# A change to a kernel

A Trainium2 kernel in Tile. Each change is traced through the code before it is run; then its result is given, and at the end why.

## The inputs

From the reference program:

~~~python
D_MODEL = 1024
BATCH = 1
SEQ = 1024
DEPTH = 2
DEC_BATCH = 8
DEC_SEQ = 8
PAST_LEN = 512
PAGE_SIZE = 128
N_META = 16
N_A_LAYERS = DEPTH // 2
N_B_LAYERS = DEPTH - N_A_LAYERS
H_A = 8
DK_A = D_MODEL // (2 * H_A)
DV_A = D_MODEL // H_A
CHUNK_A = 64
GATE_CAP = 15.0
H_B = 16
DH_B = D_MODEL // H_B
Q_BLOCK = 128
D_FF = -(-8 * D_MODEL // (3 * 256)) * 256
EPS = 1e-6
kernel_name = 'fox_mlstm_yoco_step'
_drawn_inputs = setup_inputs
def setup_inputs(seed: int = 0) -> dict:
    key = jax.random.key(seed)
    ks = jax.random.split(key, 32)
    f32 = jnp.float32
    n_pages = PAST_LEN // PAGE_SIZE
    n_phys = (DEC_BATCH * n_pages * 5) // 4
    HK, HV, HD = H_A * DK_A, H_A * DV_A, H_B * DH_B
    def nrm(k, shape, scale=1.0):
        return jax.random.normal(k, shape, f32) * scale
    def gain(k, shape):
        return 1.0 + 0.05 * jax.random.normal(k, shape, f32)
    page_table = jax.random.permutation(ks[8], n_phys)[:DEC_BATCH * n_pages].reshape(DEC_BATCH, n_pages).astype(jnp.int32)
    return {
        'x_prompt': nrm(ks[0], (BATCH, SEQ, D_MODEL)),
        'x_sample': nrm(ks[1], (DEC_BATCH, DEC_SEQ, D_MODEL)),
        'state_C': nrm(ks[2], (N_A_LAYERS, DEC_BATCH, H_A, DK_A, DV_A), 0.5),
        'state_n': nrm(ks[3], (N_A_LAYERS, DEC_BATCH, H_A, DK_A), 0.5),
        'state_m': nrm(ks[4], (N_A_LAYERS, DEC_BATCH, H_A)),
        'cache_k': nrm(ks[5], (n_phys, PAGE_SIZE, H_B, DH_B)),
        'cache_v': nrm(ks[6], (n_phys, PAGE_SIZE, H_B, DH_B)),
        'cache_logf': jax.nn.log_sigmoid(3.0 + nrm(ks[7], (n_phys, PAGE_SIZE, H_B))),
        'page_table': page_table,
        'meta_tokens': nrm(ks[9], (N_META, D_MODEL)),
        'norm_a': gain(ks[10], (N_A_LAYERS, D_MODEL)),
        'w_in_a': nrm(ks[11], (N_A_LAYERS, D_MODEL, 2 * HK + 2 * HV + 2 * H_A), D_MODEL ** -0.5),
        'b_ig_a': nrm(ks[12], (N_A_LAYERS, H_A), 0.5),
        'b_fg_a': 3.0 + nrm(ks[13], (N_A_LAYERS, H_A), 0.5),
        'mh_norm_a': gain(ks[14], (N_A_LAYERS, H_A, DV_A)),
        'w_out_a': nrm(ks[15], (N_A_LAYERS, HV, D_MODEL), HV ** -0.5),
        'norm_kv': gain(ks[16], (D_MODEL,)),
        'w_kvf': nrm(ks[17], (D_MODEL, 2 * HD + H_B), D_MODEL ** -0.5),
        'b_fg_b': 3.0 + nrm(ks[18], (H_B,), 0.5),
        'k_norm_b': gain(ks[19], (DH_B,)),
        'norm_b': gain(ks[20], (N_B_LAYERS, D_MODEL)),
        'w_qo_b': nrm(ks[21], (N_B_LAYERS, D_MODEL, HD + D_MODEL), D_MODEL ** -0.5),
        'q_norm_b': gain(ks[22], (N_B_LAYERS, DH_B)),
        'w_out_b': nrm(ks[23], (N_B_LAYERS, HD, D_MODEL), HD ** -0.5),
        'norm_ffn': gain(ks[24], (DEPTH, D_MODEL)),
        'w_gate_up': nrm(ks[25], (DEPTH, D_MODEL, 2 * D_FF), D_MODEL ** -0.5),
        'w_down': nrm(ks[26], (DEPTH, D_FF, D_MODEL), D_FF ** -0.5),
        'norm_final': gain(ks[27], (D_MODEL,)),
    }
def setup_inputs(seed=0):
    import zlib
    import numpy as np
    out = dict(_drawn_inputs(seed))
    spreads = {}
    factors = {'cache_logf': 2.945, 'norm_b': 8.0, 'q_norm_b': 8.0}
    for name, (base, spread) in spreads.items():
        noise = np.random.default_rng([zlib.crc32(name.encode()), seed]).standard_normal(out[name].shape)
        drawn = base * np.exp(spread * noise) if base else spread * noise
        out[name] = __import__('jax').numpy.asarray(drawn.astype(out[name].dtype))
    for name, factor in factors.items():
        out[name] = (out[name] * factor).astype(out[name].dtype)
    return out
~~~

## The kernel

This version passes the check below. Parts that the changes do not touch are left out, as marked.

~~~python
from contextlib import ExitStack
from itertools import chain
import concourse.bass as bass
import concourse.tile as tile
from concourse import mybir
from concourse.masks import make_identity
F32 = mybir.dt.float32
F32R = mybir.dt.float32r
I32 = mybir.dt.int32
AF = mybir.ActivationFunctionType
ALU = mybir.AluOpType
AX = mybir.AxisListType
# ... lines 13 to 16 left out
KT = D // P
# ... lines 18 to 31 left out
HA, DK, DV = 8, 64, 128
# ... lines 33 to 141 left out
class Net:
    def __init__(self, ctx, tc, I, O):
        self.ctx, self.tc, self.nc, self.I, self.O = ctx, tc, tc.nc, I, O
        self.n = 0
    def pool(self, name, bufs=1, **kw):
# ... lines 147 to 152 left out
    def mm3(self, ps, sh, sl, mh, ml, first, last):
# ... lines 154 to 156 left out
        mm(ps, sl, mh, start=False, stop=last)
    def consts(self):
        nc, I = self.nc, self.I
# ... lines 160 to 180 left out
    def gains(self, rows):
        nc, I = self.nc, self.I
        for at, src, n in (
            (G_F, I["norm_ffn"].rearrange("l d -> (l d)"), 16), (G_KV, I["norm_kv"], 8), (G_B, I["norm_b"][0], 8),
            (G_FIN, I["norm_final"], 8), (G_MH, I["mh_norm_a"][0].rearrange("h d -> (h d)"), 8),
        ):
            nc.gpsimd.dma_start(rows[at - G_F : at - G_F + n, :], src.rearrange("(k p) -> k p", p=P))
# ... lines 188 to 254 left out
    def tm_proj(self, pieces, g, pp, tag, bufs, evac, then=None, parts=()):
# ... lines 256 to 258 left out
        at = [(w, k) for w, a, b in zip(parts, ks, ks[1:]) for k in range(b - a)]
# ... lines 260 to 361 left out
    def run(self):
        nc, tc, I, O, ctx = self.nc, self.tc, self.I, self.O, self.ctx
        self.consts()
        self.hD = self.dram.tile([P, KT, T], F32, name="hD")
        self.slots = None
        self.Q, self.owed = [], []
        cy, cb = ExitStack(), ExitStack()
        with ExitStack() as c1:
# ... lines 370 to 373 left out
            with ExitStack() as c2:
# ... lines 375 to 378 left out
                H = [vt[:, KT * a : KT * b].rearrange("p (k n) -> p k n", k=KT) for a, b in self.cols.TS]
# ... lines 380 to 393 left out
            H = [self.H[:, :, a:b] for a, b in self.cols.TS]
# ... lines 395 to 409 left out
    def mlp(self, H, raws, w, l, heads=None, cb=None):
# ... lines 411 to 415 left out
        with self.pool(self.uid("nsp")) as sp, self.pool(self.uid("npp"), bufs=2, space=PSUM) as pn:
            self.ny = lambda nm: sp.tile([P, 2, SL], F32, name=nm, tag="ny", bufs=3)
# ... lines 418 to 425 left out
            slots = {x: wp.tile([P, KT * P], F32 if x < 2 else F32R, name=self.uid("slot"))
                     for x in (range(10) if cb else (*range(2, 10), 0, 1))}
            turned = ExitStack()
            with ExitStack() as c:
# ... lines 430 to 466 left out
                def unit(t, m, x):
                    ps = pp.tile([P, 512], F32, name=self.uid("pops"), tag="po")
                    if not heads and (t, m) == (0, 0):
                        (wh, wl), (xh, xl) = ws[m], self.X[t]
                        seq = [(wh, y, k) for k in range(KT) for y in (xh, xl)] + [(wl, xh, k) for k in range(KT)]
                        for i, (a, b, k) in enumerate(seq):
                            nc.tensor.matmul(ps[:, :SL], a[:, k], b[:, k], start=i == 0, stop=i == len(seq) - 1)
# ... lines 474 to 551 left out
            with cw if not cb else ExitStack(), turned:
                each = lambda t, m, x: self.add_sq(H, t, m, sp, x, KT - 4)
                if cb:
                    self.ffn(H, l, weights, order, TA, pn, pair, each, self.first_weights)
# ... lines 556 to 565 left out
def values_a(self, v, kp, gates, w_in, c3):
    nc, I = self.nc, self.I
# ... lines 568 to 573 left out
    with ExitStack() as cw, self.pool("ppA0", bufs=4, space=PSUM) as pp:
# ... lines 575 to 685 left out
        for i in range(NT + LAG):
# ... lines 687 to 689 left out
            if i == 0:
# ... lines 691 to 694 left out
                self.gains(rows)
# ... lines 696 to 749 left out
        after = None
# ... lines 751 to 782 left out
def phase_a(self, vt):
    nc, I, O = self.nc, self.I, self.O
# ... lines 785 to 789 left out
    with ExitStack() as c3:
# ... lines 791 to 804 left out
        self.woD, self.held = [], []
# ... lines 806 to 858 left out
        def heads(pp, tag, op=None, some=None):
            ready, used = [], []
            todo = [(t, h) for t in (0, 1, 2) for h in left[t]][:some]
            def ahead():
                if todo:
                    t, h = todo.pop(0)
                    og = op(self.uid("ogc")) if callable(op) else op.pop(0)
                    nc.gpsimd.dma_start(og[:, : TG[t][1] - TG[t][0]], ogD[h, :, TG[t][0] : TG[t][1]])
                    ready.append(og)
            def gate(t):
                if not left[t]:
                    return False
                while todo and (len(ready) < 3 if callable(op) else op):
                    ahead()
# ... lines 873 to 887 left out
    nc, I = self.nc, self.I
# ... lines 889 to 913 left out
    nc, I, O = self.nc, self.I, self.O
# ... lines 915 to 1027 left out
def recurrence(self, kp, rec, v, qkD, fill, gate):
    nc, I, O = self.nc, self.I, self.O
# ... lines 1030 to 1038 left out
    with ExitStack() as cr, self.pool("recAp", bufs=2, space=PSUM) as pp:
# ... lines 1040 to 1045 left out
        with self.pool("sampA") as sp:
# ... lines 1047 to 1062 left out
            ahead = r0.tile([P, HA, P], F32, name="eb2", tag="eb", bufs=2)
            nc.gpsimd.dma_start(ahead, eD[:, TT[2][0] : TT[2][1]].partition_broadcast(P))
            self.first_states(R, sp, pp, v, wcS, bm, f, self.decay_steps(1, N, tm, cap), N)
        with self.pool("rec2") as sets[2], self.pool("rec1", bufs=2) as rp, self.pool("rec3") as sets[0]:
            R, N = N, self.chunk_load(2, sets[2], *args, eb=ahead, loaded=True)
# ... lines 1068 to 1167 left out
    nc, I = self.nc, self.I
# ... lines 1169 to 1238 left out
        to, of = slice(a * 64, a * 64 + 64), slice(64 - a * 64, 128 - a * 64)
# ... lines 1240 to 1266 left out
    at, qw = R["eb"], R["qw"]
# ... lines 1268 to 1407 left out
def gate_head(self, t, h, v, og, pp, tag, ahead):
# ... lines 1409 to 1420 left out
    (nc.gpsimd if ahead else nc.vector).tensor_tensor(out=lo, in0=og[:, :n], in1=hi.bitcast(F32), op=ALU.subtract)
@_add(Net)
def ffn(self, H, l, weights, order, TA, pn, pair, each, early, end=None):
    nc, I = self.nc, self.I
# ... lines 1425 to 1433 left out
    with self.pool(f"ffn{l}") as fp, self.pool(f"ffnp{l}", space=PSUM) as pp:
# ... lines 1435 to 1549 left out
        runs = (((0, 1), range(7)),) if each else (((0, 1), range(5)), ((0,), (5, 6)), ((1,), (5, 6)))
        seq = [(hs, r, g) for hs, rs in runs for r in rs for g in groups]
        items = [(i, h) for i, (hs, _, _) in enumerate(seq) for h in hs]
        hraw, hpart, wraw, wpart = {}, {}, {}, {}
        def h_load(y):
            if y < len(items):
                i, h = items[y]
                _, z, c = seq[i]
                m = len(c)
                hraw[y] = (spare if each and y % 4 == 3 and y > 8 else self.ny(f"hr{l}_{y}"))[:, :m]
                nc.gpsimd.dma_start(hraw[y], hB[h, rounds[z][1]][:, c[0] : c[-1] + 1])
        def h_split(y):
# ... lines 1562 to 1565 left out
            h_load(y + (4 if each and y > 8 else 3))
            if each and y == 8:
                h_load(12)
        view = lambda y, m: y[:, : m * 512].rearrange("p (k n) -> p k n", k=m)
        def w_load(i):
            if i < len(seq):
                _, z, c = seq[i]
# ... lines 1573 to 1575 left out
        def w_split(i):
            if i < len(seq):
# ... lines 1578 to 1625 left out
            y = next(made, len(sums))
            sum_make(y)
            sum_load(y + 2)
        u.do("m7")
        weights.split_sums(1, 0)
        weights.sums(2)
        u.do("m5")
        weights.split(2, 0)
        weights.split_sums(2, 1)
        u.do("m4")
        weights.split(2, 1)
        u.do("m6", "m3")
        weights.split_sums(2, 0)
        for h in range(2):
            u.turns(h)
        with order:
            for x in range(2, NF):
                more = x + 1 < NF
                if more:
                    weights.sums(x + 1)
                if x + 2 < NF:
                    weights.load(x + 2)
                u = Unit(x)
                if not more:
                    w_load(2)
                    w_load(0)
                    w_load(1)
                next_sum()
                u.do("m1")
                next_sum()
                u.do("m2")
                if more:
                    weights.split(x + 1, 0)
                else:
                    w_split(0)
                    w_load(3)
                next_sum()
                u.do("m6")
                if not more:
                    h_split(0)
                    h_split(1)
                u.do("m7", "m5")
                if more:
                    weights.split_sums(x + 1, 1)
                u.do("m4")
                if more:
                    weights.split(x + 1, 1)
                else:
                    w_split(1)
                    w_load(4)
                    h_split(2)
                    h_split(3)
                if x == NF - 2:
                    for y in range(3):
                        h_load(y)
                u.do("m3")
                if more:
                    weights.split_sums(x + 1, 0)
                if u.odd:
                    for h in range(2):
                        u.turns(h)
            steps, acc, pend = iter(()), {}, []
            self.slot = (len(seq) - 4) % 4
            def ends(t):
                nonlocal steps
                steps = chain(steps, end(fp, pp, t))
            norms = {}
            def norm(t, step):
                if step == 0:
                    norms[t] = self.root(t, pn)
                elif step == 1:
                    self.diag(norms[t])
                else:
                    r = self.sums[t][0] if t < 2 else self.nr
                    self.spread(norms[t], r)
                    self.Q += self.norm_jobs(H, t, None, r, pn if t == 1 else None)
            beside = {}
            tail = None if each else Tail(self, fp, bank, pn, fs0[:, 1024:])
            if each:
                for z, t in ((4, 0), (6, 1)):
# ... lines 1706 to 1712 stand in the diff
            def square(t, m):
                if each:
                    each(t, m, count[t])
                    count[t] += 1
                elif t > 1:
                    tail.square(t, m)
            home = [((2, 0),), ((2, 2), (0, 0)), ((0, 2), (0, 4)), ((0, 6), (2, 4)), ((2, 6), (1, 0)), ((1, 2), (1, 4)),
                    ((1, 6), (3, 0)), ((3, 2), (3, 4)), ((3, 6),)]
            at = 4
            for i, (hs, z, c) in enumerate(seq if each else seq[:-2]):
                lead, last = c == groups[0], c == groups[-1]
                fresh = lead and z not in (1, 4, 6)
                wh, wl = wpart.pop(i)
                nk = wh.shape[1]
                def ahead(i=i):
                    nonlocal at
                    w_split(i + 2)
                    while at < len(items) and items[at][0] == i + 2:
                        h_split(at)
                        at += 1
# ... lines 1733 to 1738 stand in the diff
                for m, h in [(m, h) for h in hs for m in range(4)] if apart else [(m, h) for m in range(4) for h in hs]:
                    ms = slice(m * P, m * P + P)
                    ah, al = hpart[i, h]
                    if fresh:
                        acc[m, h] = bank("dps") if m < 3 or len(hs) < 2 else pn.tile(
                            [P, 512], F32, name=self.uid("dps"), tag="n")
                    o = acc[m, h][:, :SL]
                    for k in range(nk):
                        for x, (p, q) in enumerate(((wh, ah), (wh, al), (wl, ah))):
                            nc.tensor.matmul(o, p[:, k, ms], q[:, k], start=fresh and k == x == 0,
                                             stop=last and k == nk - 1 and x == 2, skip_group_check=True)
                    step = beside.get((i, m, h))
                    if step and step[1] == 0:
                        norm(*step)
                    if last:
                        for t, y in goes[z]:
                            s = 2 * h + t - 1
                            add(H[s][:, 4 * y + m], H[s][:, 4 * y + m], o)
                        if z in whole:
                            t, y = whole[z]
                            if apart:
                                square(2 * h + t - 1, 4 * y + m)
                                if m == 3:
                                    s = 2 * h + t - 1
                                    nc.scalar.dma_start(self.hL[:, :, TS[s][0] : TS[s][1]], H[s])
                            else:
                                pend.append(lambda s=2 * h + t - 1, m=4 * y + m: square(s, m))
                    if step and step[1]:
                        norm(*step)
                if last:
                    ahead()
                if last and z == 4 and not each:
# ... lines 1771 to 1780 stand in the diff
                    nc.gpsimd.dma_start(H[y][:, k : k + 2], self.hL[:, k : k + 2, TS[y][0] : TS[y][1]])
                next(steps, None)
                if each and z == 5:
                    tick(99 if c == groups[-2] else 3.3 if i > 30 else 0)
                if not last:
                    for _ in range(3):
                        if pend:
                            pend.pop(0)()
            while pend:
                pend.pop(0)()
            for _ in steps:
                pass
            if each:
                self.first_values(H, pp, pn, lambda: norm(1, 2))
            else:
                tail.finish(acc, [(wpart[i], hpart[i, 1]) for i in range(len(seq) - 2, len(seq))])
class Tail:
    def __init__(self, net, fp, bank, pn, place):
        self.net, self.bank, self.pn = net, bank, pn
        self.TT, self.TS = net.cols.TT, net.cols.TS
        self.at = self.TT[DONE[3][0]][0]
        self.sum = place[:, : net.cols.T - self.at]
        self.last = net.slots[0][:, : net.cols.T - self.at]
        self.tmp = [net.nr, fp.tile([P, net.cols.SL], F32, name="tq")]
        self.r = fp.tile([P, 2, 3], F32, name="tr")
        self.turns, self.owed, self.seen = 0, [], set()
    def settle(self):
        while self.owed:
            self.owed.pop()()
    def square(self, t, m, a=None, b=None, keep=False):
        nc = self.net.nc
        a, b = a or max(self.TS[t][0], self.at), b or self.TS[t][1]
        src, s = self.net.H[:, m, a:b], self.sum[:, a - self.at : b - self.at]
        first = t not in self.seen
        self.seen.add(t)
        self.turns += 1
        x = s if first else self.last[:, a - self.at : b - self.at] if keep else self.tmp[self.turns % 2][:, : b - a]
        nc.scalar.activation(x, src, AF.Square)
        self.settle()
        if not first and not keep:
            self.owed.append(lambda: nc.vector.tensor_tensor(out=s, in0=s, in1=x, op=ALU.add))
        return x
    def gains(self):
        net = self.net
        self.settle()
        for k in range(4, KT):
            x = net.H[:, k, self.at :]
            net.nc.scalar.activation(x, x, AF.Copy, scale=net.gain[:, G_FIN + k : G_FIN + k + 1])
    def turn(self, ps, i, k):
        self.net.nc.tensor.transpose(ps[:, k % 4 * P : k % 4 * P + P], self.net.H[:, k, slice(*self.TT[i])], self.net.ident)
    def second(self):
        nc = self.net.nc
        nc.vector.memset(self.last[:, : self.TS[3][0] - self.at], 0.0)
        self.hi = [self.bank("fin"), self.bank("fin"), self.pn.tile([P, 512], F32, name=self.net.uid("fin"), tag="n")]
        for ps, i in zip(self.hi, DONE[3]):
            for k in range(4, KT):
                self.turn(ps, i, k)
    def inverse(self, xs, ps, parts, behind):
        net, r = self.net, self.r
        nc = net.nc
        for x in xs:
            for j, s in enumerate(parts):
                nc.tensor.matmul(ps[:, x : x + 1], s[:, x * P : x * P + P], net.ones[:, :1], start=j == 0,
                                 stop=j == len(parts) - 1)
        behind()
        nc.scalar.activation(r[:, 0], ps[:, :3], AF.Sqrt, scale=1.0 / D, bias=net.eps)
        nc.vector.reciprocal(r[:, 1], r[:, 0])
    def out(self, x, lo, hi):
        net, i = self.net, DONE[3][x]
        nc, rr = net.nc, self.r[:, 1, x : x + 1]
        y = net.H[:, x, :D]
        nc.scalar.activation(y[:, 512:], hi, AF.Copy, scale=rr)
        nc.vector.scalar_tensor_tensor(out=y[:, :512], in0=lo, scalar=rr, in1=net.sq[:, :512], op0=ALU.mult, op1=ALU.mult)
        (nc.scalar if x == 2 else nc.sync).dma_start(net.O["y_prompt"][0, (i - 1) * P : i * P], y)
    def finish(self, acc, groups):
        net = self.net
        nc, H = net.nc, net.H
        for m in range(4):
            o = acc[m, 1][:, : net.cols.SL]
            todo = [(p[:, k, m * P : m * P + P], q[:, k]) for (wh, wl), (ah, al) in groups
                    for k in range(wh.shape[1]) for p, q in ((wh, ah), (wh, al), (wl, ah))]
            for j, (p, q) in enumerate(todo):
                nc.tensor.matmul(o, p, q, start=False, stop=j == len(todo) - 1, skip_group_check=True)
# ... lines 1864 to 1869 stand in the diff
            for k in ks:
                self.turn(lo[x], DONE[3][x], k)
        sums = (self.sum, self.last)
        self.inverse((0, 1, 2), ps, sums, lambda: [self.turn(p, i, 3) for p, i in zip(lo, DONE[3])])
        for x in range(3):
            self.out(x, lo[x], self.hi[x])
@_add(Net)
def final(self, t, fp, pools):
    nc, O = self.nc, self.O
    TT, T0 = self.cols.TT, self.cols.T0
    pp, pn = pools
    gr = self.sq[:, :D]
    if t == 0:
        nc.scalar.dma_start(gr, self.I["norm_final"].partition_broadcast(P))
    def turn(t0, t1, ps):
        for g in range(2):
            ps.append(pn.tile([P, 512], F32, name=self.uid("fin"), tag="n"))
            for k in range(4):
                nc.tensor.transpose(ps[g][: t1 - t0, k * P : k * P + P], self.H[:, 4 * g + k, t0:t1], self.ident)
    as_out = lambda g, a: a.rearrange("p (k n) -> p k n", k=out[g].shape[1])
    for i in DONE[t]:
        t0, t1 = TT[i]
        L = t1 - t0
        ps = []
        turn(t0, t1, ps)
        yield
        r = fp.tile([P, 4], F32, name=self.uid("fr"), tag="fr", bufs=3)[:L]
        if i == 0:
            out = [self.H[:L, :, :64], self.H[:L, :4, T0 : T0 + P]]
        else:
            out = [self.H[:L, 4 * g : 4 * g + 4, t0:t1] for g in range(2)]
        for g in range(2):
            nc.scalar.activation(out[g], as_out(g, ps[g][:L]), AF.Square, accum_out=r[:, g : g + 1])
        nc.vector.tensor_tensor(out=r[:, 2:3], in0=r[:, 0:1], in1=r[:, 1:2], op=ALU.add)
        nc.scalar.activation(r[:, 2:3], r[:, 2:3], AF.Sqrt, scale=1.0 / D, bias=self.eps[:L])
        nc.vector.reciprocal(r[:, 3:4], r[:, 2:3])
        for g in range(2):
            gs = slice(g * 512, g * 512 + 512)
            nc.vector.scalar_tensor_tensor(out=out[g], in0=as_out(g, ps[g][:L]), scalar=r[:, 3:4], in1=as_out(g, gr[:L, gs]),
                                           op0=ALU.mult, op1=ALU.mult)
            if i == 0:
                nc.sync.dma_start(as_out(g, O["y_sample"].rearrange("b t d -> (b t) d")[:, gs]), out[g][:NS])
            else:
                nc.sync.dma_start(as_out(g, O["y_prompt"][0, (i - 1) * P : i * P, gs]), out[g])
        yield
@_add(Net)
def first_values(self, H, pp, pn, begin):
    nc = self.nc
    self.value_scratch()
    halves = self.vhalves
    todo, self.v3 = self.tm_weights([self.I["w_kvf"][:, D + 768 : D + 1040]], G_KV)[1], []
    for tiles in ((0, 1), (5,), (2, 3), (4,), (6, 7), (8,)):
        vs = self.ny(f"vf{tiles[0]}").rearrange("p k t -> p (k t)")[:, :512].rearrange("p (i d) -> p i d", i=2)
        for z, i in enumerate(tiles):
            t0, t1 = TT[i]
            m = t1 - t0
            if i == 6:
                self.tick(99)
            ps = pp.tile([P, 512], F32, name=self.uid("tmps"), tag="d", bufs=6)
            for k in range(KT):
                if (i, k) == (0, 4):
                    begin()
                wh, wl = halves[k // 4]
                xh, xl = self.x_tile(i, k)
                self.mm3(ps[:m, :256], xh, xl, wh[:, k % 4, :], wl[:, k % 4, :], k == 0, k == KT - 1)
            nc.scalar.copy(vs[:m, z], ps[:m, :256])
            if i == 0:
                self.tick(2.0)
                st = self.root(3, pp, tag="d", bufs=6)
                self.tick(1.0)
            elif i == 1:
                self.diag(st)
                self.tick(2.0)
            elif i in (6, 7):
                self.v3.append(todo.pop(0)())
            elif i == 5:
                self.spread(st, self.nr)
                self.tick(99)
                self.Q += self.norm_jobs(H, 3, None, self.nr, pn)
            else:
# ... lines 1950 to 1988 left out
def phase_b(self, ys, w7, cb):
    nc, I, O = self.nc, self.I, self.O
# ... lines 1991 to 1999 left out
    with self.pool("fb", bufs=2) as fp, self.pool("fbp", bufs=2, space=PSUM) as pp:
# ... lines 2001 to 2034 left out
        self.ahead = cb.enter_context(self.pool("ahead", side="right"))
# ... lines 2036 to 2125 left out
    self.slots = None
@_add(Net)
def forget(self, lf):
    nc, I, O = self.nc, self.I, self.O
# ... lines 2130 to 2147 left out
        on = fp.tile([HB, NP], F32, name="onB")
# ... lines 2149 to 2158 left out
def softmax_rows(self, pool, s, n, mx, cq, tag, bufs=3, divide=True):
# ... lines 2160 to 2171 left out
    nc, I, O = self.nc, self.I, self.O
# ... lines 2173 to 2176 left out
    on = sp.tile([P, NQ], F32, name="cson")
# ... lines 2178 to 2237 left out
def value_page(self, b, n, pool=None):
    x = (b * NPG + n) % 8
    p = (pool if x > 3 else self.ahead).tile([P, D], F32, name=f"vp{b}{n}", tag=f"vp{x}", bufs=1)
# ... lines 2241 to 2244 left out
def sums_of(self, b, pool=None):
    nck = (pool if b % 2 else self.ahead).tile([P, PAST], F32, name=f"nck{b}", tag="nck", bufs=1)
# ... lines 2247 to 2250 left out
    nc, I, O = self.nc, self.I, self.O
# ... lines 2252 to 2385 left out
def attend_prompt(self, ys):
    nc, tc = self.nc, self.tc
    with self.pool("ap", bufs=1) as sp, self.pool("ap2", bufs=2) as s2, self.pool("app", bufs=2, space=PSUM) as pp:
# ... lines 2389 to 2392 left out
        tails = [sp.tile([P, P], F32, name=f"tail{x}") for x in range(2)]
# ... lines 2394 to 2469 left out
        for qb in (6, 5, 7):
            firsts.update({(qb, z): row(0, qb, z) for z in range(2)})
        for qb in (3,):
            firsts.update({(qb, z): row(0, qb, z) for z in range(2)})
# ... lines 2474 to 2478 left out
        for qb in (1, 2, 8):
            firsts.update({(qb, z): row(0, qb, z) for z in range(2)})
        first[0] += [place_k(0, nm) for nm in ("kh", "kl", "ql")]
        firsts.update({(4, z): row(0, 4, z) for z in range(2)})
# ... lines 2483 to 2501 left out
        def scores(hp, g):
# ... lines 2503 to 2508 left out
            for u in range(2):
# ... lines 2510 to 2522 left out
                for n in KSPLIT[qb]:
# ... lines 2524 to 2530 left out
                    last = len(parts) - 1 if at + n == nk else -1
                    for z in range(2):
                        for y, (o, e) in enumerate(parts):
                            nc.vector.tensor_tensor_reduce(
                                out=ss[z, u][:, at + o : at + e], in0=ps[z][:, o:e],
                                in1=diag[x][:, z] if y == last else ncb[:, z, at + o : at + e], scale=1.0,
# ... lines 2537 to 2555 left out
        def units(hp, g):
# ... lines 2557 to 2562 left out
            for j0 in range(0, nf, 2):
                tail = j0 + 1 == nf
                hold = {}
                def turn(j0=j0, tail=tail, hold=hold):
# ... lines 2567 to 2570 left out
                    ts = [(z, u, j0 + x) for x in range(1 if tail else 2) for z in range(2) for u in range(2)]
                    if tail:
                        ts += [(z, 1, nf) for z in range(2)]
                    if tail:
# ... lines 2575 to 2588 left out
                    if tail:
# ... lines 2590 to 2596 left out
                def prod(j0=j0, tail=tail, hold=hold):
                    th = hold["th"]
                    mm = nc.tensor.matmul
                    if tail:
# ... lines 2601 to 2607 left out
                    for x in range(1 if tail else 2):
                        for z in range(2):
                            mm(po[ds[z], :256], vr[:, j0 + x, ds[z]], th[:, x, z], start=(j0 + x == 0), stop=False)
                    if not tail:
# ... lines 2612 to 2641 left out
        with tc.manual_schedule(engines={E.PE, E.SP, E.DVE, E.Activation, E.Pool}):
# ... lines 2643 to 2649 left out
            def ahead(slot):
                nonlocal made
                n, r = divmod(slot, len(PLACES))
                while made < min(ns, LEAD + ns // 8 * n + sum(PLACES[: r + 1])):
                    next(todo, None)
                    made += 1
                    if slot == 0:
                        for _ in range(4):
                            next(gate, None)
                        exps(len(todo_exp) - 1)
# ... lines 2660 to 2662 left out
            for hp, g in groups:
                us = None
                for k in range(g + 1):
                    n = len(todo_exp)
                    ahead(slot)
# ... lines 2668 to 2679 left out
                    ahead(slot + 1)
# ... lines 2681 to 2706 left out
    arrays, I, O = {}, {}, {}
# ... lines 2708 to 2710 left out
        I[name] = nc.dram_tensor(f"in_{name}", a.shape, _mybir.dt.from_np(a.dtype), kind="ExternalInput").ap()
# ... lines 2712 to 2717 left out
~~~

## The check

Each version is built for the chip and then run in the instruction-level simulator with its race detector on. The run must end, and the outputs must be finite and agree with the reference within bounds. A version can fail by a data race, a semaphore race, a deadlock, NaN or inf, wrong values, a read of memory that it has not written, or a refusal by the build. The simulator fills memory that was never written with NaN and refuses most reads of bytes that still belong to an earlier tile. Tile gives a tile its slot at its first write; tiles of one tag take their slots in the order in which the code first writes them, while other ready work may be reordered; a deadlock over slots is found when the kernel is built.

## Change 1, to the kernel above

~~~diff
--- before.py
+++ after.py
@@ -1706,7 +1706,7 @@
                     i = 6 * z + 5
                     beside.update({(i, 1, 1): (t, 0), (i, 2, 1): (t, 1)})
                 beside[30, 0, 0] = (0, 2)
-                beside.update({(30, 0, 1): (2, 0), (30, 1, 1): (2, 1), (30, 2, 1): (2, 2)})
+                beside.update({(30, 0, 1): (2, 0), (30, 1, 1): (2, 1), (30, 3, 1): (2, 2)})
             goes = [((1, 0),), ((1, 1), (2, 1), (2, 0)), ((1, 0),), ((2, 1),), ((1, 1),), ((2, 1),), ((2, 0),)]
             whole = {2: (1, 0), 4: (1, 1), 5: (2, 1), 6: (2, 0)}
             count = [0] * 4
@@ -1733,6 +1733,8 @@
                     w_load(i + 5)
                 if not last:
                     ahead()
+                if not each and i == len(seq) - 3:
+                    tail.gains()
                 if len(seq) - 6 < i < len(seq) - 3 and each:
                     early(i - len(seq) + 5, self.slots[i - len(seq) + 5])
                 apart = each and last and z in (4, 6)
@@ -1771,10 +1773,6 @@
                     pend.append(lambda: ends(0))
                 if last and z == 6 and hs == (0,):
                     pend.append(lambda: ends(1))
-                if not each and i == len(seq) - 4:
-                    tail.gains()
-                if not each and i == len(seq) - 3:
-                    tail.second()
                 if len(seq) - 4 < i < len(seq) - 1 and each:
                     early(i - len(seq) + 3, False)
                 for y, k in home[i] if i < len(home) else ():
@@ -1864,6 +1862,8 @@
             y = H[:, m, self.TS[3][0] :]
             nc.vector.tensor_tensor(out=y, in0=y, in1=o, op=ALU.add)
             last = self.square(3, m, keep=m == 3)
+            if m == 0:
+                self.second()
         ps = self.pn.tile([P, 512], F32, name=net.uid("fin"), tag="n")
         lo = [self.bank("fin") for _ in range(3)]
         for x, ks in ((0, (0, 1)), (1, (0, 1)), (2, (0, 1)), (0, (2,)), (1, (2,)), (2, (2,))):
~~~

### Trace

1. Hunks in order.
   - Hunk 1 (`each` only): the third normalisation step of slice 2 moves from key `(30, 2, 1)` to `(30, 3, 1)`. It touches PSUM pool `pn`, tag `n`, and `self.nr`.
   - Hunk 2 (not `each`): `tail.gains()` now runs in iteration `len(seq) - 3`, before its matmuls. It writes `H[:, 4:8, at:]`.
   - Hunk 3: the old calls to `gains` and `second` are removed.
   - Hunk 4: `self.second()` runs in `finish` after `m == 0`. It touches `hi` (two `bank` tiles and one `pn` tile) and `self.last`.

2. Sizes. D_FF = 2816 gives 22 row tiles, and `i = 6 * z + 5` marks the last group of a round, so there are 6 groups per round. With `each`, seq has 42 items. Without it there are 30 + 12 + 12 = 54, and the loop covers i = 0..51.

3. Gains against squares. Does any square of k 4..7 now come after the scaling, or fall before its data is final? Round 5 for h = 1 ends at i = 47 and appends four squares of slice 3, m 4..7. Three pop at i = 48 and one at i = 49. `gains` is at i = 51 and calls `self.settle()` first. Slice 2's squares were appended at the ends of rounds 2 and 4 and pop before i = 51. Round 6 adds only to k 0..3 through `goes[6] = ((2, 0),)`. The only reader of the scaled values is `turn` for k 4..7, now in `finish`. Closed.

4. `second` in `finish`. Are enough banks free? `acc[0..3, 1]` come from `bank` since `len(hs) < 2`. Tag `d` elsewhere shows `bufs=6`, so 4 + 2 `hi` banks fill six. `lo` needs three, freed by the adds of m 0..2, all written before the `lo` turns. In `pn`, `hi[2]` and `ps` take two, and `for _ in steps: pass` has already run the `final` tiles. No wait points forward. Closed.

5. `self.last`. The memset covers columns before `TS[3][0]`; `square(3, 3, keep=True)` fills the rest. Both precede `inverse`, which reads `sums`. For m = 0, `3 in seen` already holds, so the square goes to `tmp`. `second` at m = 0 still precedes every reader of `hi`. Closed.

6. Hunk 1: is the new key reached? i = 30 is round 5, group 0, `hs = (0, 1)`, with `apart` false, so the order is (0,0), (0,1), (1,0), ... (3,0), (3,1). Key `(30, 3, 1)` is reached after the matmuls of that pair, because `if step and step[1]: norm(*step)` stands below them.

7. What does slice 2's statistic hold meanwhile? `norm(2, 0)` runs `self.root(t, pn)` at (30,0,1), `diag` follows at (30,1,1), and `spread(norms[2], r)` now at (30,3,1). `pn` has `bufs=2`. In `first_values`, `root(3, pp, tag="d", bufs=6)` receives pool and tag while `diag(st)` and `spread(st, self.nr)` receive none. A spread over partitions needs a PSUM output if done by matmul, and the only pool handed over is `root`'s, so its tile appears to live inside `st` until `spread`. The bodies of `root`, `diag` and `spread` are left out.

8. Who else wants tag `n` at i = 30? Round 5 is fresh, and for m = 3 with two halves the accumulator is `pn.tile([P, 512], ..., tag="n")`.
   - i = 29 is `apart`: h 0 finishes first, so `acc[3, 0]` is freed before `root(0)` at (29,1,1).
   - `acc[3, 1]` is freed after (29,3,1); `norms[0]` keeps its slot until (30,0,0).
   - `norms[2]` takes one slot at (30,0,1).
   - (30,3,0): `acc[3, 0]` takes the other and holds it to i = 35.
   - (30,3,1): the first matmul of `acc[3, 1]` needs the slot of `norms[2]`.

   Before the change, `spread` at (30,2,1) released that slot ahead of m = 3. Now its last use stands behind the waiting matmul.

9. Could `spread` slip ahead? This loop stands under `with order:`, whose definition is left out; elsewhere the kernel uses `tc.manual_schedule` over PE and the other engines. If TensorE keeps written order, `acc[3, 1]` waits for the release by `spread`, and `spread`'s matmul waits behind `acc[3, 1]`: a cycle. If `spread` instead allocated its own `n` tile, both slots would belong to accumulators until i = 35, and TensorE would stall there too. Only a free reordering, or a `spread` without PSUM, escapes. The Trainium skill describes TensorE matmuls as starting and completing in program order, and its reordering is only the LDWEIGHTS pull-ahead, so the chip offers no way out.

10. Values in hunk 1: `self.nr` and the queued `norm_jobs` come only one m later, before the end of i = 30, so no value fault is seen.

11. Weighing. The moves of `gains` and `second` close. The late `spread` leaves three claims on two `n` slots, with the release behind the claimant. The expected first failure is a slot deadlock found at build. The doubt is in the unseen helpers and in `order`.

Verdict before the run: it deadlocks (chance of passing: 17 in 100).

### Result

The version deadlocked.

~~~text
DeadlockException: Deadlock detected!
Tile dps_573_13327 (needed by I-13328, InstMatmult from kernel.py::1750) is waiting for a slot of tag 'n' of pool 'npp_274' (bufs=2); all of that tag's slots are held by dps_572_13320, nps_567_13282.
Tile hr0_70_13340 (needed by I-13341, InstDMACopy from kernel.py::1560) is waiting for a slot of tag 'ny' of pool 'nsp_273' (bufs=3); all of that tag's slots are held by hr0_66_13249, hr0_68_13259, hr0_69_13263.
If the tiles on a line above must be live at the same time, raise bufs= for their tag or give some of them another tag.
  line 2714, in kernel: with tile.TileContext(nc) as tc:
~~~

## Trying a fix

Steps 8 and 9 of the trace found this fault. The waiting `dps_573_13327` is `acc[3, 1]` of i = 30, `dps_572_13320` is `acc[3, 0]`, and `nps_567_13282` is the tile of `norm(2, 0)`; the key `(30, 3, 1)` puts its release behind I-13328. `hr0_70_13340` likely only queues behind that stall. The repair needs `spread` before `acc[3, 1]`, and `(30, 3, 0)` is the latest such place.

~~~diff
--- before.py
+++ after.py
@@ -1707,5 +1707,5 @@
                     beside.update({(i, 1, 1): (t, 0), (i, 2, 1): (t, 1)})
                 beside[30, 0, 0] = (0, 2)
-                beside.update({(30, 0, 1): (2, 0), (30, 1, 1): (2, 1), (30, 3, 1): (2, 2)})
+                beside.update({(30, 0, 1): (2, 0), (30, 1, 1): (2, 1), (30, 3, 0): (2, 2)})
             goes = [((1, 0),), ((1, 1), (2, 1), (2, 0)), ((1, 0),), ((2, 1),), ((1, 1),), ((2, 1),), ((2, 0),)]
             whole = {2: (1, 0), 4: (1, 1), 5: (2, 1), 6: (2, 0)}
~~~

With the key at `(30, 3, 0)`, `spread` is written after the matmuls of `acc[3, 0]` and before those of `acc[3, 1]`, so the statistic's slot can be released in time. The step still comes later than before the change. The main risk is a `spread` that takes an `n` tile of its own, though its call in `first_values` passes no pool. A fault hidden in `gains` or `second` is possible, but their bank counts of six and two close. Chance of passing: 87 in 100.

The patched version passed the check.

The run passed, so one pair earlier is enough, and `spread` needs no further `n` slot there; that it takes none was inferred from its call in `first_values`, since its body is left out. The patched version was not run on a chip. It cures the fault and adds no order beyond the need: `spread` stays one pair later than before the change and gives up the second pair. The moves of `gains` and `second` stand.

## Why change 1 failed

The rule is that a tile's first write waits while other live tiles hold all `bufs` slots of its tag, so the release of at least one of them must not be ordered behind that write. It comes from how Tile allots slots, found when the kernel is built. Before the change the key `(30, 2, 1)` protected these lines: the statistic was finished with before either m = 3 accumulator was first written.

On a chip. The build stops while the instructions are being ordered, so no program exists and nothing reaches a chip.

The trace in hindsight. The forecast of a slot deadlock was right. Step 8 decided it by listing the claims on the two `n` slots in order, and its claims at i = 30 hold. Steps 8 and 9 are wrong that the accumulators hold their slots only to i = 35: `fresh` is false for round 6, so its matmuls go on in the same tiles until i = 41. The deadlock at i = 30 does not depend on this. Steps 7 and 9 rested on the left-out bodies of `root`, `diag` and `spread` and on `order`; the failing run settles that the statistic's tile was still held and that no reordering escaped. The failing run rules out the alternative in step 9, a `spread` that needs its own `n` tile instead, since both slots would then have belonged to accumulators, while the message lists `nps_567_13282` as a holder. Step 4's count of six relied on a `bufs=6` printed elsewhere, while `bank` is left out; the failing run did not settle it, but the patched version keeps those moves and passed. The `ny` line was not foreseen.

To carry over. When a step that releases a pool tile is moved later in a loop with ordered instructions, list every first write of the same tag between the old and new places and compare the live tiles with `bufs`.
